# A change to a kernel

A Trainium2 kernel in raw Bass. Each change is traced through the code before it is run; then its result is given, and at the end why.

## The inputs

From the reference program:

~~~python
D_MODEL = 2048
BATCH = 1
SEQ = 256
DEPTH = 1
EPS = 1e-6
D_MIX = D_MODEL
RET_HEADS = 8
RET_DV = D_MIX // (2 * RET_HEADS)
RET_DK = RET_DV // 2
RET_CHUNK = 128
RET_W = RET_HEADS * RET_DV
NSA_HEADS = 8
NSA_GROUPS = 2
NSA_HPG = NSA_HEADS // NSA_GROUPS
NSA_DH = D_MIX // (2 * NSA_HEADS)
NSA_W = NSA_HEADS * NSA_DH
KV_W = NSA_GROUPS * NSA_DH
CMP_LEN = 32
CMP_STRIDE = 16
CMP_HIDDEN = 2 * NSA_DH
SEL_BLOCK = 64
SEL_TOPK = 16
SEL_QCHUNK = 32
WINDOW = 512
WIN_QBLOCK = 128
N_BUCKETS = 32
MAX_DISTANCE = 128
PEER_HEADS = 8
PEER_NKEYS = 128
PEER_N = PEER_NKEYS * PEER_NKEYS
PEER_DQ = 256
PEER_TOPK = 16
PEER_TOKCHUNK = 128
SPLITS = (RET_HEADS * RET_DK, RET_HEADS * RET_DK, RET_W, RET_W, NSA_W, 6 * KV_W, 3 * NSA_HEADS)
IN_COLS = 2 * RET_HEADS * RET_DK + 2 * RET_W + NSA_W + 6 * KV_W + 3 * NSA_HEADS
kernel_name = 'hybrid_retnet_nsa_peer'
_drawn_inputs = setup_inputs
def setup_inputs(seed: int = 0) -> dict:
    key = jax.random.key(seed)
    ks = jax.random.split(key, 16)
    nrm = jax.random.normal
    f32 = jnp.float32
    return {
        'x': nrm(ks[0], (BATCH, SEQ, D_MODEL), f32),
        'norm1_g': 1.0 + 0.02 * nrm(ks[1], (DEPTH, D_MODEL), f32),
        'w_in': nrm(ks[2], (DEPTH, D_MODEL, IN_COLS), f32) * D_MODEL ** -0.5,
        'rel_bias': 0.5 * nrm(ks[3], (N_BUCKETS, NSA_HEADS), f32),
        'ret_gn_g': 1.0 + 0.02 * nrm(ks[4], (DEPTH, RET_W), f32),
        'cmp_pe': 0.2 * nrm(ks[5], (DEPTH, 2, CMP_LEN, NSA_DH), f32),
        'cmp_w1': nrm(ks[6], (DEPTH, 2, CMP_LEN * NSA_DH, CMP_HIDDEN), f32) * (CMP_LEN * NSA_DH) ** -0.5,
        'cmp_w2': nrm(ks[7], (DEPTH, 2, CMP_HIDDEN, NSA_DH), f32) * CMP_HIDDEN ** -0.5,
        'nsa_out_g': 1.0 + 0.02 * nrm(ks[8], (DEPTH, NSA_W), f32),
        'w_out': nrm(ks[9], (DEPTH, D_MIX, D_MODEL), f32) * D_MIX ** -0.5,
        'norm2_g': 1.0 + 0.02 * nrm(ks[10], (DEPTH, D_MODEL), f32),
        'peer_wq': nrm(ks[11], (DEPTH, D_MODEL, PEER_HEADS * PEER_DQ), f32) * D_MODEL ** -0.5,
        'peer_subkeys': nrm(ks[12], (DEPTH, 2, PEER_NKEYS, PEER_DQ // 2), f32) * (PEER_DQ // 2) ** -0.5,
        'peer_u': nrm(ks[13], (DEPTH, PEER_N, D_MODEL), f32) * D_MODEL ** -0.5,
        'peer_v': 0.5 * nrm(ks[14], (DEPTH, PEER_N, D_MODEL), f32),
        'norm_f_g': 1.0 + 0.02 * nrm(ks[15], (D_MODEL,), f32),
    }
def setup_inputs(seed=0):
    import zlib
    import numpy as np
    out = dict(_drawn_inputs(seed))
    spreads = {}
    factors = {}
    for name, (base, spread) in spreads.items():
        noise = np.random.default_rng([zlib.crc32(name.encode()), seed]).standard_normal(out[name].shape)
        drawn = base * np.exp(spread * noise) if base else spread * noise
        out[name] = __import__('jax').numpy.asarray(drawn.astype(out[name].dtype))
    for name, factor in factors.items():
        out[name] = (out[name] * factor).astype(out[name].dtype)
    return out
~~~

## The kernel

This version passes the check below. Parts that the changes do not touch are left out, as marked.

~~~python
import math
from contextlib import ExitStack
import concourse.bass as bass
import numpy as np
from concourse import mybir
F32 = mybir.dt.float32
F32R = mybir.dt.float32r
U32 = mybir.dt.uint32
ALU = mybir.AluOpType
ACT = mybir.ActivationFunctionType
AX = mybir.AxisListType
P = 128
T = 256
D = 2048
KT = D // P
EPS = 1e-6
RET_HEADS, RET_DK = 8, 64
NSA_HEADS, GROUPS, DH = 8, 2, 128
HPG = NSA_HEADS // GROUPS
CMP_LEN, CMP_STRIDE = 32, 16
NCMP = (T - CMP_LEN) // CMP_STRIDE + 1
CPAD = 16
N_BUCKETS, MAX_DISTANCE = 32, 128
NEG = -1e30
PH, PK, NKEYS = 8, 16, 128
GROUP_J = 8
# ... lines 27 to 29 left out
RAW = 4
PAIRS = 8
M_OUT1, M_OUT2, M_WQ, M_PEER = 44, 52, 60, 76
HALF = NKEYS // 2
def m_u(half): return M_PEER + 2 * HALF * half
def m_v(half): return m_u(half) + HALF
def raw_at(m): return m + 8 if not isinstance(m, int) or m >= PAIRS + 8 else m if m < PAIRS else PAIRS + 2 * (m - PAIRS)
def v_halves(half): return 2 * HALF * half
TD = 192
TS = T - TD
SLOTS = PH * PK
PAIR_TILES = SLOTS * TS // P
GROUP = 4
ROUTED = 32
GATE_BLOCKS, BATCHES = HALF - ROUTED, TD // 8
GATED_EARLY = ROUTED
# ... lines 46 to 49 left out
def pair_items():
    rows = [("u", GROUP * q + x) for q in range(2) for x in range(GROUP)]
# ... lines 52 to 55 left out
ITEMS = pair_items()
# ... lines 57 to 82 left out
    out = np.zeros((N_BUCKETS + 1, len(dist)), np.float32)
    out[np.where(dist >= 0, buckets(dist), N_BUCKETS), np.arange(len(dist))] = 1.0
    return out
# ... lines 86 to 92 stand in the diff
    swap = np.zeros((P, P), np.float32)
    half = RET_DK // 2
    for m in range(P):
# ... lines 96 to 117 left out
def build(nc, a, out):
    with ExitStack() as ctx:
        def sb(name, shape, dt=F32):
            return ctx.enter_context(nc.sbuf_tensor(name, shape, dt))
        def sem(name):
            return ctx.enter_context(nc.semaphore(name))
        bank = [ctx.enter_context(nc.psum_tensor(f"bank{b}", [P, 512], F32)) for b in range(8)]
        def at(name, words, shape, dt=F32):
            return nc.alloc_sbuf_tensor_at(name, shape, dt, offset=SBUF_0 + 4 * words)
# ... lines 127 to 133 stand in the diff
        onehots_sb = at("onehots_sb", 20480, [P, 4096])
        res_back = at("res_back", 20480, [P, 4096])
# ... lines 136 to 142 stand in the diff
        choiceT = at("choiceT", 50432, [P, 3, T])
        base = at("base", 51200, [P, 3 * P + 3 * TS])
        subk = at("subk", 51776, [P, 2, NKEYS])
        gains = at("gains", 52032, [P, 2 * KT + 16])
        gate = at("gate", 52080, [P, 2, 3 * NSA_HEADS])
        small = at("small", 52128, [P, 72])
        rstd = at("rstd", 52200, [P, T])
        pairs = at("pairs", 52456, [P, 2, PAIR_TILES])
# ... lines 151 to 157 stand in the diff
        eps, rb = small[:, 32:33], small[:, 40:48]
        proj = arena[:, 0:W_IN_TILES * T]
        def tile(f, n=1): return proj[:, f * T:(f + n) * T]
        rv_tok = arena[:, 11264:13312].rearrange("p (t n) -> p t n", t=2)
        v_tok = arena[:, 13312:14336].rearrange("p (t n) -> p t n", t=2)
# ... lines 163 to 193 left out
        def ysq(c):
            at = (4096, 4608, 13312, 13824)[c]
            return arena[:, at:at + 512]
        xn = hT[:, :].rearrange("p (k t) -> p k t", k=KT)
# ... lines 198 to 206 left out
        cab = arena[:, 14336:14848].rearrange("p (s n) -> p s n", s=2)
        cab_u = arena[:, 14336:14848].bitcast(U32).rearrange("p (s n) -> p s n", s=2)
        choice = arena[:, 14848:15616].rearrange("p (s t n) -> p s t n", s=3, t=2)
        picked = arena[:, 15616:15872].rearrange("p (x n) -> p x n", x=2)
# ... lines 211 to 224 stand in the diff
        x_loaded = [sem(f"x_loaded{x}") for x in range(4)]
        bias_in_loaded, gains_loaded, base_loaded, wg_loaded, mid_loaded, decay_loaded, xres_loaded = (
            sem(s) for s in ("bias_in_loaded", "gains_loaded", "base_loaded", "wg_loaded", "mid_loaded", "decay_loaded", "xres_loaded"))
        consts_ready, act_hi_ready, act_lo_ready, sq_ready, ss_ready, log_ready, rstd_ready, xn_ready, sq_summed, sq_step, unscaled = (
            sem(s) for s in ("consts_ready", "act_hi_ready", "act_lo_ready", "sq_ready", "ss_ready", "log_ready", "rstd_ready", "xn_ready",
                             "sq_summed", "sq_step", "unscaled"))
        rows_ready, rows_copied, rows_stored, bias_loaded, cbias_ready, cbias_copied = (
            sem(s) for s in ("rows_ready", "rows_copied", "rows_stored", "bias_loaded", "cbias_ready", "cbias_copied"))
        wg_hi_ready, wg_lo_ready, gate_acc, gate_scaled, gate_turned, gate_exp, gate_step, gate_ready = (
            sem(s) for s in ("wg_hi_ready", "wg_lo_ready", "gate_acc", "gate_scaled", "gate_turned", "gate_exp", "gate_step", "gate_ready"))
        blk_ready, gelu_ready, hid_turned, hid_ready, kc_acc, kc_copied, zeroed, wide_ready, vc_acc, vch_ready, v_turned, v_copied = (
            sem(s) for s in ("blk_ready", "gelu_ready", "hid_turned", "hid_ready", "kc_acc", "kc_copied", "zeroed", "wide_ready", "vc_acc", "vch_ready",
# ... lines 237 to 239 left out
        s_acc, s_biased, s_max, s_nmax, p_exp, p_rec, p_coef, p_ready, pT_acc, pT_copied, pv_done, o_copied = (
            sem(s) for s in ("s_acc", "s_biased", "s_max", "s_nmax", "p_exp", "p_rec", "p_coef", "p_ready", "pT_acc",
                             "pT_copied", "pv_done", "o_copied"))
        swapped, rot_sin, rot_cos, rotated, rv_turned, rv_copied = (
            sem(s) for s in ("swapped", "rot_sin", "rot_cos", "rotated", "rv_turned", "rv_copied"))
        osq_ready, oss_acc, olog, orstd, mixed = (sem(s) for s in ("osq_ready", "oss_acc", "olog", "orstd", "mixed"))
        r_acc, r_decayed, y_acc, y_copied, yc_acc, yc_copied, ysq_ready, yss_acc, ylog, yrstd, silu_ready, ynorm = (
            sem(s) for s in ("r_acc", "r_decayed", "y_acc", "y_copied", "yc_acc", "yc_copied", "ysq_ready", "yss_acc", "ylog",
                             "yrstd", "silu_ready", "ynorm"))
        res_stored, q_scores, q_copied, route, route_exp, choices_ready, ch_turned, ch_copied = (
            sem(s) for s in ("res_stored", "q_scores", "q_copied", "route", "route_exp", "choices_ready", "ch_turned", "ch_copied"))
# ... lines 251 to 267 stand in the diff
        units = 2 * NSA_HEADS
        UNIT0, ROT, TURN_V, RET0 = 20, 36, 38, 41
        u_rows, v_rows = a["u_rows"], a["v"].rearrange("i j d -> (i j) d")
        block = ctx.enter_context(nc.Block())
        @block.sync
        def _(sp):
            def load(src, n):
                sp.dma_start(raw[:, n % RAW, :], src).then_inc(raw_loaded[n % RAW], 16)
# ... lines 276 to 313 left out
            for s in range(RAW):
                if s == 2:
                    sp.wait_ge(act_lo_ready, KT + 4)
# ... lines 317 to 321 left out
            with sp.Fori(0, KT // RAW) as lap:
                for s in range(RAW):
                    load_after(a["wq"][RAW * lap + s], RAW * lap + (M_WQ - RAW + s), s)
            def load_after_block(src, done, s):
# ... lines 326 to 337 stand in the diff
                    for s in range(RAW):
                        load_after_block(a["u"][RAW * lap + (HALF * half + s)], RAW * lap + (m_u(half) - RAW + s + 1), s)
                def load_v(mv, s):
# ... lines 341 to 347 stand in the diff
                first = 0 if half == 0 else HALF // GROUP_J - GATED_EARLY // GROUP_J
                for q in range(early):
                    for r in range(GROUP_J):
                        load_v(GROUP_J * q + r, r % RAW)
                        if half == 0 and q == 0 and r == 3:
                            sp.wait_ge(gate_rows, BATCHES)
                            sp.wait_ge(res_stored, 16)
                            sp.dma_start(res_back[:, :], res_dram).then_inc(res_loaded, 16)
                    if q == 1:
                        for s in range(2):
                            sp.wait_ge(gate_stored[s], 16 * (TD // 32))
                        for g in range(2):
                            load_gates(g, g)
                for q in range(early, HALF // GROUP_J):
                    x = first + q - early
                    if x >= 2:
                        sp.wait_ge(gated, GROUP_J * (x - 1))
# ... lines 365 to 381 stand in the diff
            pool.dma_start(rows_dram, head_rows.unsqueeze(1).to_broadcast([NSA_HEADS, P, BIAS_W])).then_inc(rows_stored, 16)
            pool.wait_ge(rows_stored, 16)
            pool.wait_ge(block_done, PAIRS)
            for part in range(2):
                first = P * (1 - part)
                skew = bass.AP(tensor=rows_dram.tensor, offset=P - 1 + first,
                               ap=[[BIAS_W - 1, P], [P * BIAS_W, NSA_HEADS], [1, P * (part + 1)]])
                pool.dma_start(bias[:, :, P * part:P * part + P * (part + 1)], skew).then_inc(bias_loaded, 16)
            pool.wait_ge(acc_evacuated, M_WQ)
# ... lines 391 to 396 left out
            def fetch(i):
                kind, j = ITEMS[i]
# ... lines 399 to 404 left out
            def store_gates(x):
                pool.wait_ge(gate_evac, 2 * x + 2)
                t0 = 16 * x
# ... lines 408 to 410 left out
            for b in range(PAIRS_LISTED, 4 * HALF):
                r = b - ROUTED
                if b == ROUTED:
                    pool.wait_ge(ch_copied, 3)
                if b == HALF + 8:
# ... lines 416 to 424 stand in the diff
                for i in ahead:
                    fetch(i)
        @block.tensor
        def _(pe):
            mm = nc.tensor.matmul
# ... lines 430 to 459 left out
            rows = N_BUCKETS + 1
# ... lines 461 to 490 left out
            for j in range(8):
                kind, q, slot = j // 4, j % 4, 2 * (j % 2) + 1
                weights_block(PAIRS + j, j)
                pe.wait_ge(raw_loaded[slot], 16 * (PAIRS // RAW + 1 + j // 2))
                for l in range(8):
                    at = (CMP_LEN * kind + 8 * q + l) * 30
# ... lines 497 to 521 left out
            for tt in range(2):
                for h in range(NSA_HEADS):
                    at, g = (tt * 8 + h) * CPAD, h // HPG
# ... lines 525 to 547 left out
            def weigh(u):
                h, branch = u // 2, u % 2
                g, dst = h // HPG, bank[6 + h % 2]
                at = branch * T + g * DH
# ... lines 552 to 559 left out
            def r_scores(h):
                part = slice(RET_DK * (h % 2), RET_DK * (h % 2 + 1))
# ... lines 562 to 655 left out
            with pe.Fori(1, KT // RAW) as lap:
                for s in range(RAW):
                    weights_block(RAW * lap + (M_WQ + s), s)
# ... lines 659 to 674 stand in the diff
                    for x in range(8):
                        tt, g0 = 1 - x // 4, 4 * (x % 4)
# ... lines 677 to 710 left out
            def gate_batch(b):
# ... lines 712 to 715 left out
                for t in range(8):
                    last = mm(bank[4 + 2 * (b % 2) + t // 4][:, (t % 4) * P:(t % 4 + 1) * P],
                              onehot[:, b % 2, 0, t, :], onehot[:, b % 2, 1, t, :], start=True, stop=True)
                last.then_inc(gate_rows, 1)
            for r in range(GATE_BLOCKS):
# ... lines 721 to 726 stand in the diff
                        u_block(r, r, 1, opening=(r == 0))
# ... lines 728 to 775 stand in the diff
                        for j in range(4):
# ... lines 777 to 796 stand in the diff
            def round_block(m, s, raw_slot, laps):
                ac.wait_ge(raw_loaded[raw_slot], 16 * laps)
                if not (isinstance(m, int) and m < 2):
                    ac.wait_ge(block_done, m - 1)
                do(hi[:, s % 2, :], raw[:, raw_slot, :], ACT.Copy).then_inc(hi_ready, 1)
# ... lines 802 to 804 left out
            def round_lap(m, lap, s, base_lap):
                ac.wait_ge(raw_loaded[s], 16 * lap + 16 * base_lap)
                ac.wait_ge(block_done, m - 1)
                do(hi[:, s % 2, :], raw[:, s, :], ACT.Copy).then_inc(hi_ready, 1)
            def rsqrt(src, dst, width, logged, ready, count):
                do(dst, src, ACT.Ln, bias=eps, scale=1.0 / width).then_inc(logged, 1)
                ac.wait_ge(logged, count)
                do(dst, dst, ACT.Exp, scale=-0.5).then_inc(ready, 1)
# ... lines 813 to 862 left out
            def exps(u):
# ... lines 864 to 866 left out
                do(pw[:, u % 2, P:3 * P], pw[:, u % 2, P:3 * P], ACT.Exp, bias=st[:, 3:4],
                   accum_out=st[:, 5:6]).then_inc(p_exp, 1)
# ... lines 869 to 942 left out
            def evacuate(m, s, dst, func):
                ac.wait_ge(block_done, m + 1)
                do(dst, bank[s % 2][:, 0:T], func).then_inc(acc_evacuated, 1)
# ... lines 946 to 948 left out
            with ac.Fori(1, KT // RAW) as lap:
                for s in range(RAW):
                    m = RAW * lap + (M_WQ + s)
                    round_lap(m, lap, s, (M_WQ + 8) // RAW + 1)
                    evacuate(RAW * lap + (M_WQ + s - 1), s - 1, qT[:, bass.ds(RAW * T * lap + (s - 1) * T, T)], ACT.Copy)
# ... lines 954 to 960 stand in the diff
                    cols = hcol[:, GROUP * q:GROUP * (q + 1)]
                    do(cols, cols, ACT.Gelu_apprx_tanh).then_inc(hcol_ready, 1)
            for x in range(8):
                ac.wait_ge(q_scores, x + 1)
                do(sc[:, 1 - x // 4, 4 * (x % 4):4 * (x % 4) + 4, :].rearrange("p g k -> p (g k)"),
                   bank[2 + x % 6][:, :], ACT.Copy).then_inc(q_copied, 1)
            for c in range(4):
                ac.wait_ge(res_spread, c + 1)
                do(acc[:, c * 512:(c + 1) * 512], bank[(4, 5, 2, 3)[c]][:, :], ACT.Copy, scale=0.5).then_inc(acc_begun, 1)
# ... lines 970 to 972 left out
            for c in range(4):
                do(xs[:, c * 512:(c + 1) * 512], bank[4 + c][:, :], ACT.Copy).then_inc(xs_ready, 1)
            def round_v(half, mv):
                s, n = mv % RAW, m_v(half) + 8 + mv
# ... lines 977 to 983 stand in the diff
                    do(hi[:, s % 2, cols], raw[:, s, cols], ACT.Copy).then_inc(v_hi_ready, 1)
            def gate_copy(b):
# ... lines 986 to 988 left out
                for x in range(2):
                    dst = gs[:, b // 2 % 2, 0:STORED_GROUPS * 16 * GROUP_J].rearrange("p (g t j) -> p t g j", g=STORED_GROUPS, t=16)
                    t0 = 8 * (b % 2) + 4 * x
# ... lines 992 to 1009 left out
            for half in range(2):
# ... lines 1011 to 1016 left out
                for mv in range(HALF):
                    if mv:
                        round_v(half, mv)
                    weights = hidden[:, mv * TD:(mv + 1) * TD]
# ... lines 1021 to 1043 stand in the diff
            def rest_block(m, s, raw_slot):
                dv.wait_ge(hi_ready, m + 1)
                vec.tensor_tensor(lo[:, s % 2, :], raw[:, raw_slot, :], hi[:, s % 2, :].bitcast(F32), ALU.subtract).then_inc(lo_ready, 1)
            def rest_static(m):
                rest_block(m, m, raw_at(m) % RAW)
            def rest_act(hi_count, k0, k1, src):
                dv.wait_ge(act_hi_ready, hi_count)
                vec.tensor_tensor(act[:, k0:k1, T:2 * T], src, act[:, k0:k1, 0:T].bitcast(F32), ALU.subtract).then_inc(act_lo_ready, 1)
            def scaled(m, s, dst):
                dv.wait_ge(block_done, m + 1)
                vec.tensor_tensor(dst, bank[s % 2][:, 0:T], rstd[:, :], ALU.mult).then_inc(acc_evacuated, 1)
# ... lines 1055 to 1291 left out
            done = {"route": 0, "items": 0}
# ... lines 1293 to 1297 left out
            def pair_item():
                i = done["items"]
                done["items"] += 1
                kind, j = ITEMS[i]
# ... lines 1302 to 1304 left out
                if kind == "v" and j % GROUP == 0:
                    q = j // GROUP
                    dv.wait_ge(hcol_ready, q + 1)
                    cols = slice(GROUP * q, GROUP * (q + 1))
# ... lines 1309 to 1340 left out
            def route_tokens(tt, items):
# ... lines 1342 to 1364 left out
                cols = slice(tt * P, (tt + 1) * P)
# ... lines 1366 to 1407 left out
            def apply_gates(b):
                dv.wait_ge(gate_rows, b + 1)
                for x in range(2):
                    t0 = 8 * b + 4 * x
                    rows = bank[4 + 2 * (b % 2) + x][:, :].rearrange("p (t n) -> p n t", t=4)[:, 0:GATED_EARLY, :]
                    part = hidden[:, 0:GATED_EARLY * TD].rearrange("p (n t) -> p n t", t=TD)[:, :, t0:t0 + 4]
                    last = vec.tensor_tensor(part, rows, part, ALU.mult)
                last.then_inc(gate_applied, 1)
            dv.wait_ge(acc_evacuated, M_PEER + GATED_EARLY)
# ... lines 1417 to 1420 left out
                items_to(items_by(ROUTED + b - 1))
            apply_gates(BATCHES - 1)
            items_to(items_by(HALF - 1))
# ... lines 1424 to 1430 stand in the diff
                    if x >= 0:
                        g, r = x // GROUP_J % 2, x % GROUP_J
                        if r == 0:
# ... lines 1434 to 1439 stand in the diff
                                          gs[:, g, 0:TD * GROUP_J].rearrange("p (t j) -> p t j", j=GROUP_J)[:, :, r],
                                          ALU.mult).then_inc(gated, 1)
                    for part in range(2):
                        cols = slice(part * 1024, (part + 1) * 1024)
                        dv.wait_ge(v_hi_ready, v_halves(half) + 2 * mv + part + 1)
                        vec.tensor_tensor(lo[:, mv % 2, cols], raw[:, mv % RAW, cols], hi[:, mv % 2, cols].bitcast(F32),
# ... lines 1446 to 1476 stand in the diff
    import concourse.bacc as _bacc
    from concourse.bass_utils import run_bass_kernel_spmd as _run
# ... lines 1479 to 1482 left out
    def cols(g):
        return _np.asarray(g).reshape(-1, P).T
    x, w_in = _np.asarray(x), _np.asarray(w_in)[0]
    base, mid, decay, onehots = constants()
# ... lines 1487 to 1512 left out
~~~

## The check

Each version is built for the chip and then run in the instruction-level simulator with its race detector on. The run must end, and the outputs must be finite and agree with the reference within bounds. A version can fail by a data race, a semaphore race, a deadlock, NaN or inf, wrong values, a read of memory that it has not written, or a refusal by the build. The simulator fills memory that was never written with NaN and refuses most reads of bytes that still belong to an earlier tile.

## Change 1, to the kernel above

~~~diff
--- before.py
+++ after.py
@@ -86,7 +86,7 @@
 def constants():
     eye = np.eye(P, dtype=np.float32)
     fold = np.zeros((P, 3, TS), np.float32)
-    fold[:, 1, :] = eye[:, 0:TS] + eye[:, TS:P]
+    fold[:, 1, :] = fold[:, 2, :] = eye[:, 0:TS] + eye[:, TS:P]
     base = np.concatenate([eye, np.ones((P, P), np.float32), np.tile(np.arange(P, dtype=np.float32), (P, 1)),
                            fold.reshape(P, 3 * TS)], 1)
     center = eye - 1.0 / P
@@ -127,7 +127,6 @@
         raw = at("raw", 0, [P, RAW, D])
         hi = at("hi", 8192, [P, 2, D], F32R)
         lo = at("lo", 12288, [P, 2, D], F32R)
-        kept = at("kept", 12288, [P, 2 * D])
         act = at("act", 16384, [P, KT, 2 * T], F32R)
         xs = at("xs", 16384, [P, D])
         acc = at("acc", 18432, [P, D])
@@ -136,7 +135,6 @@
         hT = at("hT", 24576, [P, 4096])
         arena = at("arena", 28672, [P, 16384])
         rows_sb = [at(f"rows_sb{b}", (20480, 22528, 40960, 43008)[b], [P, D]) for b in range(4)]
-        kept_back = at("kept_back", 40960, [P, 2 * D])
         gs = at("gs", 45056, [P, 2, 2048])
         wm = at("wm", 49152, [P, 2, 2 * TD], F32R)
         wmt = at("wmt", 49920, [P, 512])
@@ -151,7 +149,7 @@
         hcol = at("hcol", 52584, [P, PAIR_TILES])
         wcol = at("wcol", 52648, [P, PAIR_TILES])
         ident, ones, iota = base[:, 0:P], base[:, P:2 * P], base[:, 2 * P:3 * P]
-        fold_low, fold_high = base[:, 3 * P + TS:3 * P + 3 * TS], base[:, 3 * P:3 * P + 2 * TS]
+        fold_rows, fold_both = base[:, 3 * P + TS:3 * P + 2 * TS], base[:, 3 * P + TS:3 * P + 3 * TS]
         pair_rows, pair_gates = pairs[:, 0, :].bitcast(U32), pairs[:, 1, :]
         g1, g2 = gains[:, 0:KT], gains[:, KT:2 * KT]
         gn_g, out_g = gains[:, 2 * KT:2 * KT + 8], gains[:, 2 * KT + 8:2 * KT + 16]
@@ -211,14 +209,13 @@
         picked_u = arena[:, 15616:15744].bitcast(U32)
         picked_f = arena[:, 15872:16000]
         onehot = onehots_sb[:, :].rearrange("p (b s n j) -> p b s n j", b=2, s=2, n=8)
-        fold_in = arena[:, 0:2048]
-        fin = arena[:, 2048:6144]
-        squares = arena[:, 6144:10240]
+        fin_third, fin_second, fin_first = arena[:, 0:1024], arena[:, 1024:2048], arena[:, 2048:4096]
+        squares = arena[:, 4096:8192]
+        norm_row, norm_pairs = hT[:, 0:D], hT[:, D:D + 1024]
         hidden = arena[:, 0:HALF * TD]
         rows_dram = nc.dram_tensor("bias_rows", (NSA_HEADS, P, BIAS_W), F32, kind="Internal").ap()
         res_dram = nc.dram_tensor("residual", (P, 4096), F32, kind="Internal").ap()
         gate_dram = nc.dram_tensor("gate_matrix", (STORED_GROUPS, P, TD, GROUP_J), F32, kind="Internal").ap()
-        half_dram = nc.dram_tensor("half_sums", (P, 2 * D), F32, kind="Internal").ap()
         raw_loaded = [sem(f"raw_loaded{s}") for s in range(RAW)]
         hi_ready, lo_ready, block_done, cmp_done, acc_evacuated = (
             sem(s) for s in ("hi_ready", "lo_ready", "block_done", "cmp_done", "acc_evacuated"))
@@ -251,17 +248,18 @@
         exp_due, res_spread, xs_spread, acc_begun, xs_ready, picked_ready, pairs_loaded = (
             sem(s) for s in ("exp_due", "res_spread", "xs_spread", "acc_begun", "xs_ready", "picked_ready", "pairs_loaded"))
         rows_fetched = [sem(f"rows_fetched{b}") for b in range(4)]
-        dots_ready, hcol_ready, wcol_ready, acc_step, res_added, half_stored, half_loaded = (
-            sem(s) for s in ("dots_ready", "hcol_ready", "wcol_ready", "acc_step", "res_added", "half_stored", "half_loaded"))
+        dots_ready, hcol_ready, wcol_ready, acc_step, res_added = (
+            sem(s) for s in ("dots_ready", "hcol_ready", "wcol_ready", "acc_step", "res_added"))
         v_hi_ready, v_lo_ready, v_half_done = (sem(s) for s in ("v_hi_ready", "v_lo_ready", "v_half_done"))
         gate_applied = sem("gate_applied")
-        fold_ready, folded, fin_added = (sem(s) for s in ("fold_ready", "folded", "fin_added"))
+        v_second_done, folded, fin_gained, fin_ss, fin_scaled = (
+            sem(s) for s in ("v_second_done", "folded", "fin_gained", "fin_ss", "fin_scaled"))
         onehots_ready, gate_rows, gate_evac, res_loaded = (
             sem(s) for s in ("onehots_ready", "gate_rows", "gate_evac", "res_loaded"))
         gate_stored = [sem(f"gate_stored{s}") for s in range(2)]
         gate_loaded = [sem(f"gate_loaded{s}") for s in range(2)]
-        gated, wm_hi, wm_lo, half_kept, sums_done, fin_sq, fin_sum, fin_log, fin_rstd, fin_ready, gf_loaded, out_stored = (
-            sem(s) for s in ("gated", "wm_hi", "wm_lo", "half_kept", "sums_done", "fin_sq", "fin_sum", "fin_log", "fin_rstd",
+        gated, wm_hi, wm_lo, sums_done, fin_sq, fin_sum, fin_log, fin_rstd, fin_ready, gf_loaded, out_stored = (
+            sem(s) for s in ("gated", "wm_hi", "wm_lo", "sums_done", "fin_sq", "fin_sum", "fin_log", "fin_rstd",
                              "fin_ready", "gf_loaded", "out_stored"))
         def stats(u):
             return small[:, 48 + 8 * (u % 2):56 + 8 * (u % 2)]
@@ -326,12 +324,13 @@
                 sp.wait_ge(block_done, done)
                 sp.dma_start(raw[:, s, :], src).then_inc(raw_loaded[s], 16)
             def load_after_v(src, done, s):
-                sp.wait_ge(v_lo_ready, done)
+                sp.wait_ge(v_lo_ready, 2 * done)
+                sp.wait_ge(v_second_done, done)
                 sp.dma_start(raw[:, s, :], src).then_inc(raw_loaded[s], 16)
             for half in range(2):
                 for s in range(RAW):
                     if half:
-                        load_after_v(a["u"][HALF + s], 2 * (HALF - RAW + s) + 2, s)
+                        load_after_v(a["u"][HALF + s], HALF - RAW + s + 1, s)
                     else:
                         load_after(a["u"][s], M_PEER - RAW + s, s)
                 with sp.Fori(1, HALF // RAW) as lap:
@@ -341,7 +340,7 @@
                     if isinstance(mv, int) and mv < RAW:
                         load_after_block(a["v"][:, mv + HALF * half, :], m_v(half) - RAW + mv + 1, s)
                     else:
-                        load_after_v(a["v"][:, mv + HALF * half, :], 2 * mv + (v_halves(half) - 2 * RAW + 2), s)
+                        load_after_v(a["v"][:, mv + HALF * half, :], mv + (HALF * half - RAW + 1), s)
                 def load_gates(q, g):
                     sp.dma_start(gs[:, g, 0:TD * GROUP_J], gate_dram[q].rearrange("i t j -> i (t j)")).then_inc(gate_loaded[g], 16)
                 early = GATED_EARLY // GROUP_J if half == 0 else 0
@@ -365,17 +364,25 @@
                         load_gates(x, x % 2)
                     for r in range(GROUP_J):
                         load_v(GROUP_J * q + r, r % RAW)
-            sp.wait_ge(acc_step, PAIR_TILES)
-            sp.wait_ge(half_stored, 16)
-            sp.dma_start(kept_back[:, :], half_dram).then_inc(half_loaded, 16)
+            def store_pair(t0, src, count):
+                for x in range(2):
+                    sp.wait_ge(fin_ready, count)
+                    to = out[t0:t0 + TS, :].rearrange("t (c x n) -> t c x n", c=2, x=2)[:, :, x, :]
+                    sp.dma_start(to, src[TS * x:TS * (x + 1), :].rearrange("t (c n) -> t c n", c=2)).then_inc(out_stored, 16)
             sp.wait_ge(block_done, m_v(1) + 8)
-            sp.dma_start(hT[:, 0:D], a["norm_f"]).then_inc(gf_loaded, 16)
-            for tt in range(2):
-                for part in range(2):
-                    sp.wait_ge(fin_ready, 4 * tt + 2 * part + 2)
-                    cols = slice(part * D // 2, (part + 1) * D // 2)
-                    sp.dma_start(out[tt * P:(tt + 1) * P, cols], fin[:, tt * D:(tt + 1) * D][:, cols]).then_inc(out_stored, 16)
-            sp.wait_ge(out_stored, 64)
+            sp.dma_start(norm_row, a["norm_f"]).then_inc(gf_loaded, 16)
+            for x in range(2):
+                sp.dma_start(norm_pairs[TS * x:TS * (x + 1), :].rearrange("p (c n) -> p c n", c=2),
+                             a["norm_f"][0:TS, :].rearrange("p (c x n) -> p c x n", c=2, x=2)[:, :, x, :]).then_inc(gf_loaded, 16)
+            store_pair(P + TS, fin_third, 1)
+            store_pair(P, fin_second, 2)
+            for dc in (2, 0, 3, 1):
+                if dc < 2:
+                    sp.wait_ge(fin_scaled, dc + 1)
+                else:
+                    sp.wait_ge(fin_ready, dc + 1)
+                sp.dma_start(out[0:P, dc * 512:(dc + 1) * 512], fin_first[:, dc * 512:(dc + 1) * 512]).then_inc(out_stored, 16)
+            sp.wait_ge(out_stored, 128)
         @block.gpsimd
         def _(pool):
             pool.wait_ge(rows_copied, 1)
@@ -416,9 +423,6 @@
                     pool.wait_ge(res_added, 1)
                 if 6 <= r < 6 + BATCHES and r % 2 == 0:
                     store_gates(r // 2 - 3)
-                if b == 2 * HALF:
-                    pool.wait_ge(half_kept, 8)
-                    pool.dma_start(half_dram, kept[:, :]).then_inc(half_stored, 16)
                 ahead = range(items_by(b - 1), items_by(b))
                 if ahead:
                     pool.wait_ge(block_done, M_PEER + b - 1 - GATHER_LEAD)
@@ -659,16 +663,14 @@
             def u_block(r, s, half, opening=False):
                 m = r + m_u(half)
                 pe.wait_ge(raw_loaded[s], (r - s) * (16 // RAW) + 16 * ((m_u(half) + 8) // RAW + 1))
-                if opening and half:
-                    pe.wait_ge(half_kept, 2)
-                else:
+                if not opening:
                     pe.wait_ge(acc_evacuated, r + (M_PEER + HALF * half - 1))
                 for k in range(KT):
-                    last = mm(bank[s % 2][:, 0:TD], raw[:, s, k * P:(k + 1) * P], xn[:, k, 0:TD], start=(k == 0), stop=(k == KT - 1))
+                    last = mm(bank[6 * half + s % 2][:, 0:TD], raw[:, s, k * P:(k + 1) * P], xn[:, k, 0:TD], start=(k == 0), stop=(k == KT - 1))
                 last.then_inc(block_done, 1)
             pe.wait_ge(xn_ready, KT)
             for r in range(RAW):
-                u_block(r, r, 0, opening=(r == 0))
+                u_block(r, r, 0)
                 if r == 0:
                     pe.wait_ge(decay_loaded, 32)
                     pe.wait_ge(acc_evacuated, M_PEER)
@@ -721,6 +723,12 @@
                 u_block(ROUTED + r, (ROUTED + r) % RAW, 0)
                 if 1 <= r <= BATCHES:
                     gate_batch(r - 1)
+            def sum_over_pairs(free, col, count):
+                pe.wait_ge(fin_sq, count)
+                pe.wait_ge(fin_gained, count)
+                for x in range(2):
+                    last = mm(bank[free][:, col:col + 1], fold_both, small[:, col + x:col + x + 1], start=(x == 0), stop=(x == 1))
+                last.then_inc(fin_ss, 1)
             for half in range(2):
                 if half:
                     for r in range(RAW):
@@ -728,48 +736,43 @@
                     with pe.Fori(1, HALF // RAW) as lap:
                         for s in range(RAW):
                             u_block(RAW * lap + s, s, 1)
-                    pe.wait_ge(half_kept, 8)
                 else:
                     pe.wait_ge(gate_evac, BATCHES)
                     pe.wait_ge(gate_applied, BATCHES)
-                def v_block(mv, s, opening=False, closing=False):
+                def v_block(mv, s, opening=False, closing=False, gates_applied=False):
+                    pe.wait_ge(raw_loaded[s], (mv - s) * (16 // RAW) + 16 * ((m_v(half) + 8) // RAW + 1))
+                    if gates_applied:
+                        second = hidden[:, mv * TD + P:(mv + 1) * TD]
+                    else:
+                        pe.wait_ge(gated, mv + (HALF * half + 1 - GATED_EARLY))
+                        second = wmt[:, (s % 2) * TD + P:(s % 2 + 1) * TD]
+                    for dc in range(4):
+                        rows = slice(TS * (dc % 2), TS * (dc % 2 + 1))
+                        last = mm(bank[4 + dc // 2][rows, :], second, raw[:, s, dc * 512:(dc + 1) * 512],
+                                  start=opening, stop=closing, skip_group_check=True)
+                    last.then_inc(v_second_done, 1)
                     pe.wait_ge(wm_hi, mv + (HALF * half + 1))
                     pe.wait_ge(wm_lo, mv + (HALF * half + 1))
-                    w, vh, vl = wm[:, s % 2, :], hi[:, s % 2, :], lo[:, s % 2, :]
-                    whole, packed, rest = w[:, 0:P], w[:, P:2 * P], w[:, 2 * P:3 * P]
-                    def split_loaded(part):
-                        pe.wait_ge(v_hi_ready, 2 * mv + (v_halves(half) + 1 + part))
-                        pe.wait_ge(v_lo_ready, 2 * mv + (v_halves(half) + 1 + part))
-                    def second_tile(dc):
-                        cols = slice(dc * 512, (dc + 1) * 512)
-                        mm(bank[4 + dc][:, :], packed, vh[:, cols], start=opening, stop=False, skip_group_check=True)
-                        return mm(bank[4 + dc][0:TS, :], packed[:, 0:TS], vl[:, cols], start=False, stop=closing, skip_group_check=True)
-                    def first_tile(dc):
+                    if opening:
+                        pe.wait_ge(acc_evacuated, M_PEER + HALF)
+                    whole, rest, vh, vl = wm[:, s % 2, 0:P], wm[:, s % 2, P:2 * P], hi[:, s % 2, :], lo[:, s % 2, :]
+                    for dc in range(4):
+                        if dc % 2 == 0:
+                            pe.wait_ge(v_hi_ready, 2 * mv + (v_halves(half) + 1 + dc // 2))
+                            pe.wait_ge(v_lo_ready, 2 * mv + (v_halves(half) + 1 + dc // 2))
                         cols = slice(dc * 512, (dc + 1) * 512)
                         mm(bank[dc][:, :], whole, vl[:, cols], start=opening, stop=False, skip_group_check=True)
                         mm(bank[dc][:, :], whole, vh[:, cols], start=False, stop=False, skip_group_check=True)
-                        return mm(bank[dc][:, :], rest, vh[:, cols], start=False, stop=closing, skip_group_check=True)
-                    if closing:
-                        for dc in range(4):
-                            if dc % 2 == 0:
-                                split_loaded(dc // 2)
-                            second_tile(dc).then_inc(sums_done, 1)
-                        for dc in range(4):
-                            last = first_tile(dc)
-                            if dc < 3:
-                                last.then_inc(sums_done, 1)
-                    else:
-                        for dc in range(4):
-                            if dc % 2 == 0:
-                                split_loaded(dc // 2)
-                            second_tile(dc)
-                            last = first_tile(dc)
-                            if dc == 1:
-                                last.then_inc(v_half_done, 1)
+                        last = mm(bank[dc][:, :], rest, vh[:, cols], start=False, stop=closing, skip_group_check=True)
+                        if dc == 1:
+                            last.then_inc(v_half_done, 1)
+                        elif closing and dc < 3:
+                            last.then_inc(sums_done, 1)
+                        if closing and dc == 2:
+                            sum_over_pairs(7, 2, 4)
                     last.then_inc(block_done, 1)
-                pe.wait_ge(acc_evacuated, M_PEER + HALF * (half + 1))
                 for s in range(RAW):
-                    v_block(s, s, opening=(s == 0))
+                    v_block(s, s, opening=(half == 0 and s == 0), gates_applied=(half == 0))
                 if half == 0:
                     pe.wait_ge(res_loaded, 16)
                     for dc in range(4):
@@ -777,20 +780,28 @@
                             k = 4 * dc + j
                             mm(bank[dc][:, j * P:(j + 1) * P], res_back[:, k * T:k * T + P],
                                ident, start=False, stop=False, skip_group_check=True)
-                            last = mm(bank[4 + dc][0:TS, j * P:(j + 1) * P], res_back[:, k * T + P:k * T + TD],
-                                      ident, start=False, stop=False, skip_group_check=True)
+                    for c in range(2):
+                        for j in range(4):
+                            for x in range(2):
+                                k = 8 * c + 4 * x + j
+                                last = mm(bank[4 + c][TS * x:TS * (x + 1), j * P:(j + 1) * P], res_back[:, k * T + P:k * T + TD],
+                                          ident, start=False, stop=False, skip_group_check=True)
                     last.then_inc(res_added, 1)
-                with pe.Fori(1, HALF // RAW - 1) as lap:
+                    for mv in range(RAW, GATED_EARLY):
+                        v_block(mv, mv % RAW, gates_applied=True)
+                with pe.Fori(GATED_EARLY // RAW if half == 0 else 1, HALF // RAW - 1) as lap:
                     for s in range(RAW):
                         v_block(RAW * lap + s, s)
                 for s in range(RAW):
-                    v_block(HALF - RAW + s, s, closing=(s == RAW - 1))
-            pe.wait_ge(acc_step, PAIR_TILES)
-            for dc in range(4):
-                pe.wait_ge(fold_ready, dc + 1)
-                cols = slice(dc * 512, (dc + 1) * 512)
-                mm(bank[4 + dc][:, :], fold_high, acc[:, cols], start=True, stop=False)
-                mm(bank[4 + dc][:, :], fold_low, fold_in[:, cols], start=False, stop=True).then_inc(folded, 1)
+                    v_block(HALF - RAW + s, s, closing=(half == 1 and s == RAW - 1))
+                    if half == 1 and s == 0:
+                        pe.wait_ge(acc_step, PAIR_TILES)
+                        for dc in range(4):
+                            last = mm(bank[6 + dc // 2][TS * (dc % 2):TS * (dc % 2 + 1), :], fold_rows, acc[:, dc * 512:(dc + 1) * 512],
+                                      start=True, stop=True)
+                        last.then_inc(folded, 1)
+                    if half == 1 and s == 2:
+                        sum_over_pairs(6, 0, 2)
         @block.scalar
         def _(ac):
             do = nc.scalar.activation
@@ -954,7 +965,7 @@
             evacuate(M_PEER - 1, 1, qT[:, (KT - 1) * T:KT * T], ACT.Copy)
             def hidden_block(half, r):
                 ac.wait_ge(block_done, m_u(half) + r + 1)
-                do(hidden[:, r * TD:(r + 1) * TD], bank[r % 2][:, 0:TD], ACT.Gelu_apprx_tanh).then_inc(acc_evacuated, 1)
+                do(hidden[:, r * TD:(r + 1) * TD], bank[6 * half + r % 2][:, 0:TD], ACT.Gelu_apprx_tanh).then_inc(acc_evacuated, 1)
             def pair_gelus(b):
                 for q in gelus_at(b):
                     ac.wait_ge(dots_ready, GROUP * (q + 1))
@@ -977,7 +988,7 @@
                 ac.wait_ge(raw_loaded[s], 16 * (n // RAW + 1))
                 for part in range(2):
                     if part == 0 and mv >= 2:
-                        ac.wait_ge(v_half_done, (HALF - 1) * half + mv - 1)
+                        ac.wait_ge(v_half_done, HALF * half + mv - 1)
                     else:
                         ac.wait_ge(block_done, m_v(half) + mv - 1)
                     cols = slice(part * 1024, (part + 1) * 1024)
@@ -1021,23 +1032,36 @@
                     if half or mv >= GATED_EARLY:
                         ac.wait_ge(gated, mv + (HALF * half + 1) - GATED_EARLY)
                         weights = wmt[:, (mv % 2) * TD:(mv % 2 + 1) * TD]
-                    do(wm[:, mv % 2, 0:TD], weights, ACT.Copy).then_inc(wm_hi, 1)
+                    do(wm[:, mv % 2, 0:P], weights[:, 0:P], ACT.Copy).then_inc(wm_hi, 1)
                     pair_gelus((2 * half + 1) * HALF + mv)
-                if half == 0:
-                    ac.wait_ge(block_done, m_v(0) + HALF)
-                    for b in range(8):
-                        do(kept[:, b * 512:(b + 1) * 512], bank[b][:, :], ACT.Copy).then_inc(half_kept, 1)
-            for b in range(8):
-                tt = b // 4
-                if tt == 0:
-                    ac.wait_ge(fin_added, b + 1)
-                    do(squares[:, b * 512:(b + 1) * 512], fin[:, b * 512:(b + 1) * 512], ACT.Square, accum_out=small[:, b:b + 1]).then_inc(fin_sq, 1)
+            def square(src, x):
+                do(squares[:, x * 512:(x + 1) * 512], src, ACT.Square, accum_out=small[:, x:x + 1]).then_inc(fin_sq, 1)
+            nc.scalar.preload_act_table_set("natural_log_exp_and_others")
+            ac.wait_ge(folded, 1)
+            for c in range(2):
+                square(bank[6 + c][:, :], c)
+            ac.wait_ge(fin_ss, 1)
+            rsqrt(bank[6][:, 0:1], small[:, 8:9], D, fin_log, fin_rstd, 1)
+            ac.wait_ge(v_second_done, 2 * HALF)
+            for c in range(2):
+                square(bank[4 + c][:, :], 2 + c)
+            for dc in range(4):
+                if dc == 1:
+                    ac.wait_ge(v_half_done, 2 * HALF)
+                elif dc == 3:
+                    ac.wait_ge(fin_ss, 2)
+                    rsqrt(bank[7][:, 2:3], small[:, 9:10], D, fin_log, fin_rstd, 2)
+                    ac.wait_ge(block_done, m_v(1) + HALF)
                 else:
-                    ac.wait_ge(folded, b - 3)
-                    do(squares[:, b * 512:(b + 1) * 512], bank[b][:, :], ACT.Square, accum_out=small[:, b:b + 1]).then_inc(fin_sq, 1)
-                if b % 4 == 3:
-                    ac.wait_ge(fin_sum, tt + 1)
-                    rsqrt(small[:, 8 + tt:9 + tt], small[:, 10 + tt:11 + tt], D, fin_log, fin_rstd, tt + 1)
+                    ac.wait_ge(sums_done, dc // 2 + 1)
+                square(bank[dc][:, :], 4 + dc)
+            ac.wait_ge(fin_sum, 1)
+            rsqrt(small[:, 12:13], small[:, 10:11], D, fin_log, fin_rstd, 3)
+            ac.wait_ge(fin_rstd, 3)
+            ac.wait_ge(fin_gained, 7)
+            for dc in range(2):
+                first = fin_first[:, dc * 512:(dc + 1) * 512]
+                do(first, first, ACT.Copy, scale=small[:, 10:11]).then_inc(fin_scaled, 1)
         @block.vector
         def _(dv):
             vec = nc.vector
@@ -1424,7 +1448,6 @@
             for half in range(2):
                 if half:
                     items_to(items_by(3 * HALF - 1))
-                    dv.wait_ge(half_stored, 16)
                 for mv in range(HALF):
                     gated_rows = hidden[:, mv * TD:(mv + 1) * TD]
                     x = mv + HALF * half - GATED_EARLY
@@ -1434,6 +1457,7 @@
                             dv.wait_ge(gate_loaded[g], 16 * (x // (2 * GROUP_J) + 1))
                         if x >= 2:
                             dv.wait_ge(wm_lo, x - 1 + GATED_EARLY)
+                            dv.wait_ge(v_second_done, x - 1 + GATED_EARLY)
                         dv.wait_ge(acc_evacuated, M_PEER + HALF * half + min(mv + 2, HALF))
                         gated_rows = wmt[:, (mv % 2) * TD:(mv % 2 + 1) * TD]
                         vec.tensor_tensor(gated_rows, hidden[:, mv * TD:(mv + 1) * TD],
@@ -1446,31 +1470,35 @@
                                           ALU.subtract).then_inc(v_lo_ready, 1)
                     dv.wait_ge(wm_hi, mv + (HALF * half + 1))
                     both = wm[:, mv % 2, :]
-                    vec.tensor_tensor(both[:, 2 * P:3 * P], gated_rows[:, 0:P], both[:, 0:P].bitcast(F32), ALU.subtract)
-                    vec.tensor_tensor(both[:, P + TS:2 * P], gated_rows[:, P:TD], both[:, P:P + TS].bitcast(F32),
-                                      ALU.subtract).then_inc(wm_lo, 1)
+                    vec.tensor_tensor(both[:, P:2 * P], gated_rows[:, 0:P], both[:, 0:P].bitcast(F32), ALU.subtract).then_inc(wm_lo, 1)
                     items_to(items_by((2 * half + 1) * HALF + mv - 1))
-            dv.wait_ge(gf_loaded, 16)
-            dv.wait_ge(half_loaded, 16)
-            for dc in range(4):
-                dv.wait_ge(sums_done, 7 + dc + 1)
-                vec.tensor_tensor(fold_in[:, dc * 512:(dc + 1) * 512], bank[4 + dc][:, :],
-                                  kept_back[:, D + dc * 512:D + (dc + 1) * 512], ALU.add).then_inc(fold_ready, 1)
-            for dc in range(4):
-                if dc < 3:
-                    dv.wait_ge(sums_done, 7 + 4 + dc + 1)
-                else:
-                    dv.wait_ge(block_done, m_v(1) + HALF)
-                vec.tensor_tensor(fin[:, dc * 512:(dc + 1) * 512], bank[dc][:, :],
-                                  kept_back[:, dc * 512:(dc + 1) * 512], ALU.add).then_inc(fin_added, 1)
-            for tt in range(2):
-                dv.wait_ge(fin_sq, 4 * tt + 4)
-                vec.tensor_reduce(small[:, 8 + tt:9 + tt], small[:, 4 * tt:4 * tt + 4], AX.X, ALU.add).then_inc(fin_sum, 1)
-                dv.wait_ge(fin_rstd, tt + 1)
-                for b in range(4 * tt, 4 * tt + 4):
-                    src = bank[b][:, :] if tt else fin[:, b * 512:(b + 1) * 512]
-                    vec.scalar_tensor_tensor(out=fin[:, b * 512:(b + 1) * 512], in0=src, scalar=small[:, 10 + tt:11 + tt],
-                                             in1=hT[:, (b % 4) * 512:(b % 4 + 1) * 512], op0=ALU.mult, op1=ALU.mult).then_inc(fin_ready, 1)
+            dv.wait_ge(gf_loaded, 48)
+            dv.wait_ge(folded, 1)
+            for c in range(2):
+                cols = slice(c * 512, (c + 1) * 512)
+                dv.wait_ge(fin_sq, c + 1)
+                vec.tensor_tensor(fin_third[:, cols], bank[6 + c][:, :], norm_pairs[:, cols], ALU.mult).then_inc(fin_gained, 1)
+            dv.wait_ge(fin_rstd, 1)
+            dv.wait_ge(fin_gained, 2)
+            vec.tensor_scalar(fin_third, fin_third, small[:, 8:9], None, ALU.mult).then_inc(fin_ready, 1)
+            for c in range(2):
+                dv.wait_ge(fin_sq, c + 3)
+                cols = slice(c * 512, (c + 1) * 512)
+                vec.tensor_tensor(fin_second[:, cols], bank[4 + c][:, :], norm_pairs[:, cols], ALU.mult).then_inc(fin_gained, 1)
+            for dc in range(3):
+                dv.wait_ge(fin_sq, dc + 5)
+                cols = slice(dc * 512, (dc + 1) * 512)
+                vec.tensor_tensor(fin_first[:, cols], bank[dc][:, :], norm_row[:, cols], ALU.mult).then_inc(fin_gained, 1)
+            dv.wait_ge(fin_rstd, 2)
+            dv.wait_ge(fin_gained, 4)
+            vec.tensor_scalar(fin_second, fin_second, small[:, 9:10], None, ALU.mult).then_inc(fin_ready, 1)
+            dv.wait_ge(fin_sq, 8)
+            vec.tensor_reduce(small[:, 12:13], small[:, 4:8], AX.X, ALU.add).then_inc(fin_sum, 1)
+            dv.wait_ge(fin_rstd, 3)
+            dv.wait_ge(fin_gained, 7)
+            vec.tensor_scalar(fin_first[:, 1024:1536], fin_first[:, 1024:1536], small[:, 10:11], None, ALU.mult).then_inc(fin_ready, 1)
+            vec.scalar_tensor_tensor(out=fin_first[:, 1536:2048], in0=bank[3][:, :], scalar=small[:, 10:11], in1=norm_row[:, 1536:2048],
+                                     op0=ALU.mult, op1=ALU.mult).then_inc(fin_ready, 1)
 def kernel(x, norm1_g, w_in, rel_bias, ret_gn_g, cmp_pe, cmp_w1, cmp_w2, nsa_out_g, w_out, norm2_g, peer_wq,
            peer_subkeys, peer_u, peer_v, norm_f_g):
     import numpy as _np
~~~

### Trace

1. The diff in order.
- `constants`: `fold[:, 2, :]` now equals `fold[:, 1, :]`.
- `kept`, `kept_back`, `half_dram` and their semaphores go; `fold_rows` and `fold_both` arrive.
- The arena is split into `fin_third` 0:1024, `fin_second` 1024:2048, `fin_first` 2048:4096 and `squares` 4096:8192. `norm_row` and `norm_pairs` lie in `hT`.
- Sync: V slots are reloaded after `v_lo_ready` and `v_second_done`. Three norm loads, eight stores.
- Pool: the half-sum store goes.
- PE: half 1's U blocks use banks 6/7. Tokens 128..191 accumulate as plain fp32 in banks 4/5, split over partitions. Banks 0..5 accumulate through both halves. The fold follows block 60, with sums over pairs.
- ACT: `wm` holds P columns. The tail has squares, three rsqrts and two scalings.
- DVE: one remainder of the weights, an added wait on `v_second_done`, a new tail.

2. Layout. `base` is 384 + 192 = 576 words, 51200 to 51776, where `subk` starts. `fold_rows` is [128, 64] and `fold_both` [128, 128]. Output m of a product with `fold_both` sums partitions k with k%64 == m%64, as the packed layout needs. `wm` has 384 columns and 256 are used by the V blocks. `squares` at x=7 ends at 4096 columns, its exact width.

3. Are the new PSUM outputs legal? `bank[4 + dc // 2][rows, :]` has 64 rows starting at 0 or 64, and `second` has 192 - 128 = 64 columns. The Trainium skill's page on the TensorEngine puts column tiles at 0/32/64/96 by output start. `start=opening` for dc=0 covers quadrants 0,1 of bank 4 and dc=1 quadrants 2,3. The skill's PSUM page makes clearing per bank and quadrant, so neither opening clears the other. N is 512, one bank.

4. Residual. k = 8c+4x+j has k//4 = 2c+x, and goes to `bank[4+c]` rows 64x, column block j. Block `dc` goes to bank 4+dc//2, rows 64*(dc%2). These agree.

5. Opening banks. Block 0 writes banks 4/5 before the `acc_evacuated` wait. Their previous users are the gate batches, and `gate_evac` and `gate_applied` are both waited at BATCHES. Banks 0/1 are opened after `acc_evacuated, M_PEER + HALF`. Nothing printed touches banks 0..5 between halves, since U(1) is on 6/7.

6. U(1) without a wait at r=0: bank 6 was last used by the gates, already evacuated. r=1 waits for M_PEER+64 and uses bank 7. r=2 waits for M_PEER+65, so block 0 has left bank 6. At r=63 the wait is M_PEER+126, so block 61 has left bank 7.

7. Raw slots. Half 0, mv=4: `done`=1, so `v_lo_ready`≥2 and `v_second_done`≥1, which is block 0. U(1) slot 0: done=61, block 60. Half 1, mv=63: done=124, mv 59 of half 1. PE's new direct read waits `raw_loaded`: at mv=0, 16*(148//4+1)=16*38, the same as `round_v` with n=148. A lap adds 4*4=16.

8. Gated weights. PE at mv=32 waits `gated`≥1; in half 1 at mv=0, ≥33. DVE's x is 0 and 32 there. Blocks 0..31 read `hidden` after `gate_applied`. The loop starts at lap 8, mv=32, and runs to lap 14; 60..63 are static. Can `wmt` be overwritten early? Global block n waits `v_second_done`≥n-1, so n-2, the same slot's last reader, is done. At half 1 mv=0 that is 63, block 62.

9. hi/lo slots. `v_half_done` now rises in all 64 blocks of half 0. For half 1 mv the wait 64+mv-1 means global block 64+mv-2. The new constant matches; the old HALF-1 was for a block that skipped it.

10. Closing block: dc=0 gives `sums_done` 1, dc=1 `v_half_done` 128, dc=2 `sums_done` 2, dc=3 `block_done`. ACT waits exactly these. No instruction needs two increments.

11. Deadlock at the fold? PE stops after mv 60 on `acc_step`≥64. DVE can do mv=62: `v_second_done`≥125 holds, and ACT's `round_v(1,62)` needs 125 half blocks and `block_done` through mv 60. DVE mv=63 needs 126, which needs PE past the fold. So all pair items must finish by `items_to(items_by(253))` at mv=62. The body of `items_by` is left out, so this cannot be settled; no printed line shows an item left for 254.

12. Stop after mv 62: `sum_over_pairs(6, 0, 2)` waits `fin_sq`≥2 and `fin_gained`≥2. ACT must finish mv=63 first: `round_v(1,63)` needs `v_half_done` 126 and blocks through 61, all done. DVE at mv=63 needs `v_second_done` 126, also done. Then `folded` is already set, both squares run, DVE multiplies, and PE resumes. `gf_loaded` needs only `block_done` m_v(1)+8 and sync's earlier loads, whose waits end at mv 59.

13. In block 63 after dc=2, PE waits for 4 and 4. ACT's squares of banks 4/5 need `v_second_done` 128, given at the block's start; before them `fin_ss`≥1 is met by step 12. DVE reaches gained 4 after `fin_rstd` 1. No cycle.

14. Bank collisions in the tail. DVE reads each bank after ACT's square of it (`fin_sq` c+1, c+3, dc+5, 8). PE overwrites bank 6 column 0 after gained 2, and bank 7 column 2 after gained 4; ACT reads those after `fin_ss`. The fold into 6/7 follows the last U evacuation, because `gated` for mv≥62 required M_PEER+128, but PE at mv 60 has `gated` 93 with min(62,64)=62 only. Does that leave U(1) 62 and 63 unevacuated?

15. That needs a closer line. ACT evacuates r=0..63 before its V loop with in-order Gelu activations; the exact interleaving is in left-out lines 1011 to 1016. Block 60 needed `wm_hi` 125, issued by ACT in the `mv` loop after those evacuations, and ScalarE's queue is strict FIFO. The fold also waits `acc_step`. At mv=62 the DVE wait is 64 before `items_to(items_by(253))`. If items end earlier, FIFO position and `wm_hi` remain; ACT's own increments complete in that order. Closed.

16. Arena reuse. `squares` overlays hidden rows 21..42, read by DVE's gating; ACT waits `folded`, behind `gated` 93. `fin_*` overlays rows 0..21, read earlier by DVE itself, and DVE waits `folded`, behind `gated` 93. `rows_sb[2]` begins at arena 12288, untouched. `norm_row` and `norm_pairs` overlay `xn`, whose last U reader precedes m_v(1).

17. Values. `small[0:2]`, `[2:4]` and `[4:8]` hold the three groups; rstd goes to 8, 9, 10. `small[:, 12:13]` is written by the reduce after `fin_sq` 8. ACT scales columns 0:1024 of `fin_first` after gained 7 and rstd 3; DVE scales 1024:2048. `norm_pairs` rows 64x hold chunk 2c+x, matching the banks. Stores: 4 + 4 = 8 DMAs, 128. `fin_ready` reaches 4, `fin_scaled` 2.

18. Operands: DVE has one PSUM input each time; ACT Copy takes a [P,1] scale. `preload_act_table_set` is not shown elsewhere; whether the builder has it cannot be read. The Trainium skill's ScalarE page lists that set name, with copy-like fillers in every set.

19. Weighing: no printed line breaks. The riskiest new access is the fold into banks 6/7 in mid-stream, closed by `wm_hi`; the remaining doubt is `items_by(253)`. The forecast is a pass.

Verdict before the run: it passes the check (chance of passing: 80 in 100).

### Result

The version passed the check. It also gave the right result on a Trainium2 chip.

## Why change 1 passed

A near version failed with a data race:

~~~text
PsumBankConflict: PSUM bank conflict (core 0): DVE READ(bank6) and the earlier Activation READ(bank6) both use PSUM bank 6, partitions 0-31, and nothing orders them: the earlier instruction is Activation instruction #829 and engine DVE is only synchronized with Activation instructions through #828.
Prior Instruction I-10062 : ACT Activation wait:S[folded]>=1 out=[dt.float32@arena_58_set+4096:[[16384, 128], [1, 512]], dt.float32@small_71_set:[[72, 128], [1, 1]]] in=[dt.float32@bank6_set:[[512, 128], [1, 512]], 0, 1, 0] func=ActivationFunctionType.Square  update:S[fin_sq]++1
[cut]
~~~

From that version to this one:

~~~diff
--- before.py
+++ after.py
@@ -1477,17 +1477,15 @@
             for c in range(2):
                 cols = slice(c * 512, (c + 1) * 512)
+                dv.wait_ge(fin_sq, c + 1)
                 vec.tensor_tensor(fin_third[:, cols], bank[6 + c][:, :], norm_pairs[:, cols], ALU.mult).then_inc(fin_gained, 1)
             dv.wait_ge(fin_rstd, 1)
             dv.wait_ge(fin_gained, 2)
             vec.tensor_scalar(fin_third, fin_third, small[:, 8:9], None, ALU.mult).then_inc(fin_ready, 1)
-            dv.wait_ge(v_second_done, 2 * HALF)
             for c in range(2):
+                dv.wait_ge(fin_sq, c + 3)
                 cols = slice(c * 512, (c + 1) * 512)
                 vec.tensor_tensor(fin_second[:, cols], bank[4 + c][:, :], norm_pairs[:, cols], ALU.mult).then_inc(fin_gained, 1)
             for dc in range(3):
-                if dc == 1:
-                    dv.wait_ge(v_half_done, 2 * HALF)
-                else:
-                    dv.wait_ge(sums_done, dc // 2 + 1)
+                dv.wait_ge(fin_sq, dc + 5)
                 cols = slice(dc * 512, (dc + 1) * 512)
                 vec.tensor_tensor(fin_first[:, cols], bank[dc][:, :], norm_row[:, cols], ALU.mult).then_inc(fin_gained, 1)
~~~

The tail is where this could most easily break. Two engines read each finished PSUM bank: ACT's `square(...)` and DVE's multiply by the norm row.

Both start from the same signal. ACT issues `ac.wait_ge(folded, 1)` and then squares `bank[6 + c]`, while DVE issues `dv.wait_ge(folded, 1)` and multiplies from the same bank. `folded` orders each of them behind PE, but not against each other.

The line that closes it is `dv.wait_ge(fin_sq, c + 1)`. Only ACT increments `fin_sq`, once per square, so the value c+1 means that the square of `bank[6 + c]` has completed. `fin_sq, c + 3` does the same for banks 4 and 5, `dc + 5` for banks 0 to 2, and 8 for bank 3.

The near version lacks that line. Its message names the DVE READ of bank6 against the Activation READ by I-10062, the Square that waits on `folded` and updates `fin_sq`, and says DVE was synchronized only through #828, one short of #829.

The message supplies the rule that two reads of one bank conflict. The Trainium skill's PSUM page agrees: ScalarE-read with VectorE-read on one bank and quadrant raises the collision on trn2. The other banks' missing `fin_sq` waits were likely faults too (the uncut message shows only bank 6).

The trace in hindsight. The forecast was right. Step 14 decided it: it set each DVE read behind ACT's square (`fin_sq` c+1, c+3, dc+5, 8), exactly the order that the near version lacked for banks 6 and 7, 4 and 5, and 0 to 2. Recounted: `gated` 93 at mv 60, `v_second_done` 125 at mv 62 and 126 at mv 63, `raw_loaded` 16*38, and 128 for the eight stores. Step 19 ranked the fold into banks 6/7 as riskiest, although the near fault sat in the reads after it. Step 11's doubt about `items_by(253)` and step 18's about `preload_act_table_set` rested on lines not printed; the completed run settles both. Step 15 relied on left-out lines 1011 to 1016 for ACT's order, and the clean race check supports it.

To carry over. When a change makes ScalarE and VectorE both read a finished PSUM bank straight from PSUM in the same quadrant, check that one is ordered behind the other's completed read of that bank, for instance by a wait on its completion count. A shared wait on the matmul orders neither reader against the other, and read against read still collides.
